# A change to a kernel

A Trainium2 kernel in raw Bass. Each change is traced through the code before it is run; then its result is given, and at the end why.

## The inputs

From the reference program:

~~~python
D_MODEL = 1024
BATCH = 1
SEQ = 256
DEPTH = 1
DEC_BATCH = 8
DEC_SEQ = 4
PAST_LEN = 2048
PAGE_SIZE = 128
N_META = 16
D_HG = D_MODEL // 2
HG_HEADS = 4
HG_DK = D_HG // HG_HEADS
HG_DV = D_HG // HG_HEADS
HG_CHUNK = 16
D_SSM = D_MODEL - D_HG
SSM_GROUP = 16
SSM_GROUPS = D_SSM // SSM_GROUP
SSM_STATE = 64
D_IN = 4 * D_HG + D_SSM
PEER_HEADS = 8
PEER_NKEYS = 128
PEER_EXPERTS = PEER_NKEYS * PEER_NKEYS
PEER_TOPK = 16
PEER_DHALF = 128
PEER_BLOCK = 256
DN_ALPHA = (2.0 * DEPTH) ** 0.25
DN_BETA = (8.0 * DEPTH) ** -0.25
LN_EPS = 1e-5
RMS_EPS = 1e-6
kernel_name = 'hymba_hgrn2_s5_peer_step'
F32 = jnp.float32
~~~

The reference program's inputs, by name, type and shape:

~~~text
x_prompt: float32 [1, 256, 1024]
x_sample: float32 [8, 4, 1024]
state_hgrn: float32 [1, 8, 4, 128, 128]
state_ssm_re: float32 [1, 8, 32, 64]
state_ssm_im: float32 [1, 8, 32, 64]
meta_tokens: float32 [16, 1024]
ln_emb_g: float32 [1024]
ln_emb_b: float32 [1024]
lb_logits: float32 [2, 512]
w_in: float32 [1, 1024, 2560]
b_in: float32 [1, 2560]
hg_norm_g: float32 [1, 512]
ssm_a_re: float32 [1, 32, 64]
ssm_a_im: float32 [1, 32, 64]
ssm_log_dt: float32 [1, 32]
ssm_b_re: float32 [1, 32, 64, 16]
ssm_b_im: float32 [1, 32, 64, 16]
ssm_c_re: float32 [1, 32, 16, 64]
ssm_c_im: float32 [1, 32, 16, 64]
ssm_d: float32 [1, 512]
w_glu: float32 [1, 512, 512]
b_glu: float32 [1, 512]
w_out: float32 [1, 1024, 1024]
ln1_g: float32 [1, 1024]
ln1_b: float32 [1, 1024]
peer_w_q: float32 [1, 1024, 2048]
peer_keys: float32 [1, 8, 2, 128, 128]
peer_u: float32 [1, 16384, 1024]
peer_v: float32 [1, 16384, 1024]
ln2_g: float32 [1, 1024]
ln2_b: float32 [1, 1024]
~~~

## The kernel

This version passes the check below. Parts that the changes do not touch are left out, as marked.

~~~python
from contextlib import ExitStack
import concourse.bass as bass
from concourse import mybir
from concourse.alu_op_type import AluOpType as ALU
ACT = mybir.ActivationFunctionType
F32 = mybir.dt.float32
F32R = mybir.dt.float32r
U8 = mybir.dt.uint8
U32 = mybir.dt.uint32
AX = mybir.AxisListType.X
P = 128
D = 1024
DC = D // P
META, SEQ, NB, NS = 16, 256, 8, 4
NPROMPT = META + SEQ
NSAMP = NB * NS
NT = NPROMPT + NSAMP
TILES = [(0, 128), (128, 128), (256, 48)]
T2P = 16
HEADS = 4
DHG = 512
NPAIR = 16
SC = 4
NCH = NT // SC
NCP = NPROMPT // SC
PH = 8
# ... lines 27 to 32 stand in the diff
LOWEST = -3.4028234663852886e38
# ... lines 34 to 39 left out
for _name, _n in (("bq", 4), ("bf", 4), ("bu", 4), ("bglu", 4), ("lb0", 4), ("lb1", 4), ("are", 16),
                  ("aim", 16), ("ldt", 16), ("d", 16), ("h0", 2 * NPAIR * NB)):
# ... lines 42 to 48 stand in the diff
        ARENA = 16512
        def at(name, first, shape, dt=F32):
            return nc.alloc_sbuf_tensor_at(name, shape, dt, offset=ARENA + 4 * first)
        def sem(name):
            return ctx.enter_context(nc.semaphore(name))
        bank = [ctx.enter_context(nc.psum_tensor(f"bank{i}", [P, 512], F32)) for i in range(8)]
# ... lines 55 to 64 stand in the diff
        pool_tmp = at("pool_tmp", 19872, [P, 4, 256])
        v_tok = at("v_tok", 17824, [P, 3, DHG])
        gate = at("gate", 19360, [P, 3, DHG])
        keysT = at("keysT", 17824, [P, 2 * PH, NK])
        toep = at("toep", 20896, [P, NPAIR, P])
        rows_ln1 = at("rows_ln1", 20896, [P, 2, D])
# ... lines 71 to 90 left out
        x_tok = at("x_tok", 36864, [P, 3, D])
        ident = at("ident", 39936, [P, P])
        iota = at("iota", 40064, [P, P])
# ... lines 94 to 112 left out
        store = at("store", 0, [P, NK, NP])
        xw = at("xw", 40192, [P, 2, DC, NP], F32R)
        raw = at("raw", 44800, [P, 4, D])
        parts = at("parts", 48896, [P, 4, 2, D // 2], F32R)
        idx_f = at("idx_f", 30688, [P, 3, 3, P])
        SPLIT = 80
# ... lines 119 to 125 left out
        tk_ab = at("tk_ab", 32480, [P, 2, 2, TOPK], U32)
# ... lines 127 to 139 stand in the diff
        y_t = at("y_t", 0, [P, DC, NT])
        rows_ln2 = at("rows_ln2", 2432, [P, 2, D])
# ... lines 142 to 150 left out
        stats = vec(36)
        mv = vec(6)
        rstd = vec(6)
        lbv = vec(24)
        rms = vec(12)
        JOBS = [("xT", t, i) for t in range(3) for i in range(2)]
# ... lines 157 to 163 left out
        for h in LEVELS:
            JOBS += [("att", h, t) for t in level_tiles(h)]
            if h == 0:
                JOBS += [("y", b) for b in range(3)]
        JOBS += [("kend", t) for t in range(3)]
# ... lines 169 to 178 stand in the diff
        ps_read = [sem(f"ps_read{i}") for i in range(8)]
# ... lines 180 to 191 stand in the diff
        masks_sem = sem("masks_sem")
# ... lines 193 to 199 left out
        rows1_sem = sem("rows1_sem")
        s0_sem = sem("s0_sem")
        out_sem = sem("out_sem")
        uv_landed = [sem(f"uv_landed{i}") for i in range(4)]
        dch, ach, pch = sem("vector_chain"), sem("scalar_chain"), sem("gpsimd_chain")
        ln_var = sem("ln_var")
        ln_std = sem("ln_std")
        x0_ready = sem("x0_ready")
# ... lines 208 to 239 left out
        glu_s = sem("glu_s")
        x1_ready = sem("x1_ready")
        xw_ready = sem("xw_ready")
# ... lines 243 to 245 left out
        hi_ready = sem("hi_ready")
        lo_ready = sem("lo_ready")
# ... lines 248 to 254 stand in the diff
        wlo_ready = sem("wlo_ready")
        zero_ready = sem("zero_ready")
        yT_ready = sem("yT_ready")
        yj_full = sem("yj_full")
        yj_read = sem("yj_read")
        rows2_sem = sem("rows2_sem")
        y_out_ready = sem("y_out_ready")
# ... lines 262 to 266 left out
            def link(ins):
                count[0] += 1
                ins.then_inc(s, 1)
                eng.wait_ge(s, count[0])
# ... lines 271 to 288 left out
        def mask(h, t):
# ... lines 290 to 292 left out
            else:
# ... lines 294 to 302 stand in the diff
        a_bar = (ar, ai)
# ... lines 304 to 318 stand in the diff
            def load_w(n):
                if n >= 2:
                    computed(sp, *W_LAST[n - 2])
                w, c0 = w_groups[n]
                sp.dma_start(w_ring[:, n % 2, :, :],
                             w[:, c0:c0 + 512].rearrange("(c p) e -> p c e", p=P)).then_inc(w_loaded[n % 2], 16)
# ... lines 325 to 327 left out
            sp.dma_start(rows_v[:, 0:2, :].rearrange("p a b -> p (a b)"),
                         rows_in[2, :].partition_broadcast(P)).then_inc(rowsv_sem, 16)
            sp.dma_start(rows_v[:, 2, :], rows_in[7, 0:DHG].partition_broadcast(P)).then_inc(rowsv_sem, 16)
# ... lines 331 to 350 left out
            for i in range(2):
                sp.dma_start(rows_ln1[:, i, :], rows_in[3 + i, :].partition_broadcast(P)).then_inc(rows1_sem, 16)
# ... lines 353 to 355 left out
            sp.dma_start(keysT[:, :, :], keys_t).then_inc(keys_sem, 16)
            sp.wait_ge(fins_ready, 1)
            sp.dma_start(ssm_out, fins[:, :, :, :].rearrange("p a b c -> p (a b c)")).then_inc(out_sem, 16)
            evacuated(sp, "S", 2)
            sp.dma_start(hg_prompt.rearrange("h k v -> k h v"), s_prompt[:, :, :]).then_inc(out_sem, 16)
# ... lines 361 to 378 stand in the diff
            sp.dma_start(y_prompt[0:112, :], x_tok[META:P, 0, :]).then_inc(out_sem, 16)
            sp.wait_ge(y_out_ready, 2)
            sp.dma_start(y_prompt[112:240, :], x_tok[:, 1, :]).then_inc(out_sem, 16)
            sp.wait_ge(y_out_ready, 3)
            sp.dma_start(y_prompt[240:256, :], x_tok[0:T2P, 2, :]).then_inc(out_sem, 16)
            sp.dma_start(y_sample, x_tok[T2P:48, 2, :]).then_inc(out_sem, 16)
            sp.wait_ge(out_sem, 16 * 14)
        @block.tensor
        def _(pe):
            def begin(*name):
                n = J[name]
                if n >= 8:
                    pe.wait_ge(ps_read[n % 8], n // 8)
                return bank[n % 8]
            mm = nc.tensor.matmul
# ... lines 394 to 398 left out
            def x_transposes(kind, t):
                t0, n = TILES[t]
                for i in range(2):
                    transposes((kind, t, i), [(x_tok[:n, t, (4 * i + c) * P:(4 * i + c + 1) * P], n)
                                              for c in range(4)])
# ... lines 404 to 407 left out
            def weights(n):
                pe.wait_ge(w_loaded[n % 2], 16 * (n // 2 + 1))
                return w_ring[:, n % 2, :, :]
# ... lines 411 to 528 left out
            for g in range(NB):
# ... lines 530 to 533 left out
                last.then_inc(ps_full, 1)
            pe.wait_ge(z_moved, 16 * 16)
            pe.wait_ge(wglu_sem, 16)
            for m in range(4):
                b = begin("glu", m)
                for c in range(4):
                    last = mm(b[:, 0:NT], wglu[:, c, m * P:(m + 1) * P],
                              z_t[:, c, :, :].rearrange("p j n -> p (j n)"), start=c == 0, stop=c == 3)
                last.then_inc(ps_full, 1)
# ... lines 543 to 623 stand in the diff
                for s in range(2):
# ... lines 625 to 631 stand in the diff
                                      skip_group_check=True)
                        if c % 4 == 3:
                            last.then_inc(parts_used, 1)
            pe.wait_ge(yT_ready, 1 + DC)
# ... lines 636 to 643 left out
        @block.scalar
# ... lines 645 to 652 stand in the diff
            A(mag, zr, ACT.Exp).then_inc(mag_ready, 1)
            act.wait_ge(lb_arg, 1)
            A(lbv[:, 0:8], lbv[:, 0:8], ACT.Exp).then_inc(lb_exp, 1)
            act.wait_ge(sin_arg, 1)
            A(sn, r_, ACT.Sin)
            A(cs, absr, ACT.Sin).then_inc(sin_ready, 1)
# ... lines 659 to 664 left out
            for m in range(4):
                computed(act, "u", m)
                b = bank_of("u", m)
                bias = col("bu")[:, m:m + 1]
# ... lines 669 to 722 left out
            A(rms[:, :], rms[:, :], ACT.Sqrt).then_inc(rms_ready, 1)
            for m in range(4):
                computed(act, "glu", m)
                b = bank_of("glu", m)
                readout(A(du[:, 4 * m:4 * m + 4, :].rearrange("p a n -> p (a n)"), b[:, 0:NT], ACT.Sigmoid,
                          bias=col("bglu")[:, m:m + 1]), "glu", m)
            for t, (t0, n) in enumerate(TILES):
# ... lines 730 to 827 stand in the diff
            link(V.tensor_tensor(zi, col("aim"), dt_, ALU.mult))
            link(V.tensor_scalar(kk_, zi, 0.15915494309189535, ROUND, ALU.mult, ALU.add))
            link(V.tensor_scalar(kk_, kk_, ROUND, None, ALU.subtract))
# ... lines 831 to 836 left out
            V.tensor_scalar(absr, t1, -1.0, 1.5707963267948966, ALU.mult, ALU.add).then_inc(sin_arg, 1)
            link(V.tensor_tensor(lbv[:, 20:24], col("lb0"), col("lb1"), ALU.max))
            V.tensor_tensor(lbv[:, 0:4], col("lb0"), lbv[:, 20:24], ALU.subtract)
            V.tensor_tensor(lbv[:, 4:8], col("lb1"), lbv[:, 20:24], ALU.subtract).then_inc(lb_arg, 1)
# ... lines 841 to 932 left out
                readout(V.tensor_tensor(gate[:n, t, :], bank_of("gate", t)[:n, :], rows_v[:n, 1, :], ALU.add),
                        "gate", t)
# ... lines 935 to 1008 left out
            for t, (t0, n) in enumerate(TILES):
# ... lines 1010 to 1012 left out
                V.tensor_tensor(o_tok[:n, t, :], o_tok[:n, t, :], gate[:n, t, :], ALU.mult).then_inc(og_ready, 1)
            for m in range(4):
                evacuated(dve, "glu", m)
                sg = du[:, 4 * m:4 * m + 4, :]
                V.tensor_tensor(ossm_t[:, m, 0:NPROMPT].rearrange("p (n j) -> p j n", j=SC),
# ... lines 1018 to 1033 stand in the diff
                    k = slice(8 * half, 8 * half + 8)
                    for s, v, ix in srcs:
# ... lines 1036 to 1039 left out
                    if half == 0:
                        link(last)
                        for s, v, ix in srcs:
# ... lines 1043 to 1049 stand in the diff
                    V.tensor_copy(tk_idxf[:n, :, :], tk_idx[:n, :, :])
                    link(V.tensor_tensor(tk_cand[:n, :, :, :],
                                         v[:, :, 0, :].unsqueeze(3).broadcast_to([n, 2, TOPK, TOPK]),
# ... lines 1053 to 1075 left out
            V.tensor_tensor(scv, scv, tk_sum[:, :].unsqueeze(2).broadcast_to([P, 24, TOPK]),
                            ALU.subtract).then_inc(tk_neg, 1)
            dve.wait_ge(tk_exp, 1)
            link(V.reduce_sum(tk_sum[:, :], scv, AX))
            link(V.reciprocal(tk_sum[:, :], tk_sum[:, :]))
            for t in range(3):
                V.tensor_tensor(idx_f[:, t, 2, :].rearrange("p (h k) -> p h k", k=TOPK), tk_sc[:, t, :, :],
# ... lines 1083 to 1121 stand in the diff
            for t, (t0, n) in enumerate(TILES):
                for i in range(2):
                    k = 2 * t + i
# ... lines 1125 to 1133 stand in the diff
            G = pool
            G.memset(w1[:, :, :, :, :, :].rearrange("p r a j g c -> p (r a j g c)"), 0.0).then_inc(zeroed, 1)
            G.memset(c_pow[:, :, :, :, :, :].rearrange("p r a t g c -> p (r a t g c)"), 0.0).then_inc(zeroed, 1)
            G.memset(toep[:, :, :].rearrange("p a s -> p (a s)"), 0.0).then_inc(zeroed, 1)
# ... lines 1138 to 1162 left out
            while size < NCP:
                done = 0
                count = min(size, NCP - size)
                while done < count:
                    n = min(14, count - done)
                    src = slice(done, done + n)
                    dst = slice(size + done, size + done + n)
# ... lines 1170 to 1179 left out
            G.memset(att[:, :, :, :].rearrange("p t h s -> p (t h s)"), 0.0).then_inc(zeroed, 1)
# ... lines 1181 to 1188 left out
            tot = pre[:, :, NPROMPT:NT].rearrange("p h (b j) -> p b h j", j=NS)[:, :, :, NS - 1:NS]
            for b in range(NB):
# ... lines 1191 to 1208 stand in the diff
           peer_u, peer_v, ln2_g, ln2_b):
    import numpy as np
    import concourse.bacc as bacc
    from concourse.bass_utils import run_bass_kernel_spmd
    def arr(a):
        return np.asarray(a)
# ... lines 1215 to 1232 left out
    rows = np.stack([arr(ln_emb_g), arr(ln_emb_b), b_in0[1024:2048], arr(ln1_g)[0], arr(ln1_b)[0],
# ... lines 1234 to 1237 left out
    last = [m & ((h < 4) | ((s < T2P) & (t < T2P))) for m, h in zip(full, (0, 1, 2, 4, 8))]
# ... lines 1239 to 1241 left out
    consts = np.concatenate([np.eye(P), np.tile(np.arange(P), (P, 1)), group[:, None] == np.arange(9)[None, :]],
                            axis=1).astype(np.float32)
# ... lines 1244 to 1252 stand in the diff
    outs = {"y_prompt": [SEQ, D], "y_sample": [NSAMP, D], "hg_prompt": [HEADS, P, P],
# ... lines 1254 to 1264 left out
~~~

## The check

Each version is built for the chip and then run in the instruction-level simulator with its race detector on. The run must end, and the outputs must be finite and agree with the reference within bounds. A version can fail by a data race, a semaphore race, a deadlock, NaN or inf, wrong values, a read of memory that it has not written, or a refusal by the build. The simulator fills memory that was never written with NaN and refuses most reads of bytes that still belong to an earlier tile.

## Change 1, to the kernel above

~~~diff
--- before.py
+++ after.py
@@ -27,6 +27,14 @@
 NK = 128
 TOPK = 16
 NP = NT - META
+PTILES = [(0, 128), (128, 128), (256, 32)]
+QB = 2 * PH
+U_ROUND = QB // 4
+V_ROUND = U_ROUND + NK // 4
+ROUNDS = V_ROUND + NK // 4
+V_HALF = 8 * V_ROUND
+BY_ACT = 4
+BY_VEC = 8 - BY_ACT
 ALPHA = 2.0 ** 0.25
 LN_EPS = 1e-5
 RMS_EPS = 1e-6
@@ -42,7 +50,7 @@
     COLS[_name] = (sum(n for _, n in COLS.values()), _n)
 NCOLS = sum(n for _, n in COLS.values())
 def trunk(nc, x_prompt, x_sample, meta, state, cols_in, s5bc, rows_in, masks_in, consts_in,
-          w_in, w_glu, w_out, w_q, keys_t, uv,
+          w_in, w_glu, w_out, keys_t, blocks,
           y_prompt, y_sample, hg_prompt, hg_sample, ssm_out):
     ctx = ExitStack()
     with ctx:
@@ -55,10 +63,9 @@
         w_ring = at("w_ring", 0, [P, 2, DC, 512])
         x_t = at("x_t", 8192, [P, DC, NT])
         z_t = at("z_t", 8192, [P, 4, SC, NCH])
-        x1_t = at("x1_t", 8192, [P, DC, NT])
         c_pow = at("c_pow", 10656, [P, 2, NPAIR, 5, 2, 16])
         v_mask = at("v_mask", 10656, [48, 9, DHG])
-        q_peer = at("q_peer", 10656, [P, 2 * PH, NT])
+        q_peer = at("q_peer", 10656, [P, 2 * PH, NP])
         rows_v = at("rows_v", 15776, [P, 3, DHG])
         wglu = at("wglu", 15776, [P, 4, DHG])
         rows_emb = at("rows_emb", 17824, [P, 2, D])
@@ -127,13 +134,12 @@
         tk_abf = at("tk_abf", 32544, [P, 2, 2, TOPK])
         tk_cand = at("tk_cand", 32608, [P, 2, TOPK, TOPK])
         tk_eq = at("tk_eq", 33120, [P, 2, 2, TOPK, TOPK])
-        idx_t = at("idx_t", 40192, [P, 2, NT])
-        g_all = at("g_all", 40800, [P, NT])
-        g_hi = at("g_hi", 41104, [P, NT], F32R)
-        g_lo = at("g_lo", 41408, [P, NT])
-        hot1 = at("hot1", 41712, [P, 8, P], F32R)
-        hot_hi = at("hot_hi", 42736, [P, 8, P], F32R)
-        hot_lo = at("hot_lo", 43760, [P, 8, P], F32R)
+        idx_t = at("idx_t", 40192, [P, 3, NP])
+        hot1 = at("hot1", 41056, [P, 16, P])
+        hot2 = at("hot2", 43104, [P, 2, BY_VEC, P])
+        apart = at("apart", 44128, [P, BY_ACT, P])
+        hot_g = at("hot_g", 44800, [P, 16, P])
+        assert BY_VEC <= 4 and BY_ACT <= 5
         w_hi = at("w_hi", 40192, [P, 2, NP], F32R)
         w_lo = at("w_lo", 40768, [P, 2, NP], F32R)
         zero = at("zero", 41344, [P, 512])
@@ -169,10 +175,16 @@
         JOBS += [("o", 0), ("S", 0), ("o", 1), ("S", 1), ("o", 2), ("S", 2)]
         JOBS += [("Sb", b) for b in range(NB)]
         JOBS += [("glu", m) for m in range(4)] + [("oT", t) for t in range(3)]
-        JOBS += [("mix", t, i) for i in range(2) for t in range(3)]
-        JOBS += [("x1T", t, i) for t in range(3) for i in range(2)]
-        for g in range(4):
-            JOBS += [("Q", 4 * g + m) for m in range(4)] + [("sc", g, t) for t in range(3)]
+        for t in range(3):
+            JOBS += [("mix", t, i) for i in range(2)]
+            if t >= 1:
+                JOBS += [("x1T", t - 1, i) for i in range(2)]
+        JOBS += [("x1T", 2, i) for i in range(2)]
+        for m in range(QB):
+            JOBS += [("Q", m)]
+            if m % 4 == 0 and m > 0:
+                JOBS += [("sc", m // 4 - 1, t) for t in range(3)]
+        JOBS += [("sc", 3, t) for t in range(3)]
         J = {name: n for n, name in enumerate(JOBS)}
         assert len(J) == len(JOBS)
         ps_full = sem("ps_full")
@@ -180,12 +192,20 @@
         def bank_of(*name):
             return bank[J[name] % 8]
         def computed(eng, *name):
-            eng.wait_ge(ps_full, J[name] + 1)
+            if name[0] == "Q":
+                eng.wait_ge(parts_used, 4 + 2 * (name[1] + 1))
+            else:
+                eng.wait_ge(ps_full, sum(other[0] != "Q" for other in JOBS[:J[name] + 1]))
         def readout(ins, *name):
             ins.then_inc(ps_read[J[name] % 8], 1)
         def evacuated(eng, *name):
             eng.wait_ge(ps_read[J[name] % 8], J[name] // 8 + 1)
-        x_in = sem("x_in")
+        def x1_parts(t, i, a):
+            t0, n = TILES[t]
+            m = max(META - t0, 0)
+            return (bank_of("x1T", t, i)[:, 0:4 * n].rearrange("p (c n) -> p c n", n=n)[:, :, m:n],
+                    xw[:, a, 4 * i:4 * i + 4, t0 + m - META:t0 + n - META])
+        x_in = [sem(f"x_in{t}") for t in range(3)]
         cols_sem = sem("cols_sem")
         rows_sem = sem("rows_sem")
         consts_sem = sem("consts_sem")
@@ -248,7 +268,12 @@
         parts_used = sem("parts_used")
         gelu_done = sem("gelu_done")
         idxT_full = sem("idxT_full")
-        hot_ready = sem("hot_ready")
+        idxT_ready = sem("idxT_ready")
+        hot1_ready = sem("hot1_ready")
+        hot2_ready = sem("hot2_ready")
+        apart_ready = sem("apart_ready")
+        gate_act = sem("gate_act")
+        gate_pool = sem("gate_pool")
         hot_used = sem("hot_used")
         g_used = sem("g_used")
         whi_ready = sem("whi_ready")
@@ -294,9 +319,8 @@
                 m, w, n = masks[:48, 768 + k * 48:768 + (k + 1) * 48], 48, 48
             return m.unsqueeze(1).broadcast_to([n, HEADS, w])
         w_groups = [(w_in, 2048), (w_in, 512), (w_in, 0), (w_in, 1024), (w_in, 1536),
-                    (w_out, 0), (w_out, 512), (w_q, 0), (w_q, 512), (w_q, 1024), (w_q, 1536)]
-        W_LAST = [("u", 3), ("f", 3), ("q", 3), ("v", 2), ("gate", 2), ("mix", 2, 0), ("mix", 2, 1)]
-        W_LAST += [("Q", 4 * g + 3) for g in range(4)]
+                    (w_out, 0), (w_out, 512)]
+        W_LAST = [("u", 3), ("f", 3), ("q", 3), ("v", 2), ("gate", 2)]
         W_GROUP = {"u": 0, "f": 1, "q": 2, "v": 3, "gate": 4}
         (dt_, zr, zi, mag, sn, cs, ar, ai, kk_, r_, den, nr, t1, t2, cr, ci, p2r, p2i, a4r, a4i,
          m4, absr) = s5v
@@ -304,15 +328,15 @@
         block = ctx.enter_context(nc.Block())
         @block.sync
         def _(sp):
-            sp.dma_start(x_tok[0:META, 0, :], meta).then_inc(x_in, 16)
-            sp.dma_start(x_tok[META:P, 0, :], x_prompt[0:112, :]).then_inc(x_in, 16)
-            sp.dma_start(x_tok[:, 1, :], x_prompt[112:240, :]).then_inc(x_in, 16)
-            sp.dma_start(x_tok[0:T2P, 2, :], x_prompt[240:256, :]).then_inc(x_in, 16)
-            sp.dma_start(x_tok[T2P:48, 2, :], x_sample).then_inc(x_in, 16)
+            sp.dma_start(x_tok[0:META, 0, :], meta).then_inc(x_in[0], 16)
+            sp.dma_start(x_tok[META:P, 0, :], x_prompt[0:112, :]).then_inc(x_in[0], 16)
+            for i in range(2):
+                sp.dma_start(rows_emb[:, i, :], rows_in[i, :].partition_broadcast(P)).then_inc(rows_sem, 16)
+            sp.dma_start(x_tok[:, 1, :], x_prompt[112:240, :]).then_inc(x_in[1], 16)
+            sp.dma_start(x_tok[0:T2P, 2, :], x_prompt[240:256, :]).then_inc(x_in[2], 16)
+            sp.dma_start(x_tok[T2P:48, 2, :], x_sample).then_inc(x_in[2], 16)
             sp.dma_start(cols[:, :], cols_in).then_inc(cols_sem, 16)
             sp.dma_start(s5raw[:, :, :, :].rearrange("p a b c -> p (a b c)"), s5bc).then_inc(cols_sem, 16)
-            for i in range(2):
-                sp.dma_start(rows_emb[:, i, :], rows_in[i, :].partition_broadcast(P)).then_inc(rows_sem, 16)
             sp.dma_start(ident[:, :], consts_in[:, 0:P]).then_inc(consts_sem, 16)
             sp.dma_start(iota[:, :], consts_in[:, P:2 * P]).then_inc(consts_sem, 16)
             sp.dma_start(lane[:, :], consts_in[:, 2 * P:2 * P + 9]).then_inc(consts_sem, 16)
@@ -361,18 +385,21 @@
             for b in range(NB):
                 evacuated(sp, "Sb", b)
                 sp.dma_start(hg_sample[b].rearrange("h k v -> k h v"), s_samp[:, b, :, :]).then_inc(out_sem, 16)
-            for n in range(7, 11):
-                load_w(n)
             computed(sp, "mix", 2, 1)
             sp.wait_ge(out_sem, 16 * 10)
             for s in range(4):
-                sp.dma_start(raw[:, s, :], uv[s]).then_inc(uv_landed[s], 16)
-            with sp.Fori(0, 2 * NK // 4 - 1, 1) as i:
+                sp.dma_start(raw[:, s, :], blocks[s]).then_inc(uv_landed[s], 16)
+            def load_blocks(i):
                 for s in range(4):
                     sp.wait_ge(lo_ready, 8 * i + 2 * (s + 1))
-                    sp.dma_start(raw[:, s, :], uv[bass.ds(4 * i + (s + 4), 1)].squeeze(0)
+                    sp.dma_start(raw[:, s, :], blocks[bass.ds(4 * i + (s + 4), 1)].squeeze(0)
                                  ).then_inc(uv_landed[s], 16)
-            sp.wait_ge(parts_used, 4 * NK + 4)
+            with sp.Fori(0, V_ROUND, 1) as i:
+                load_blocks(i)
+            sp.wait_ge(zero_ready, 1)
+            with sp.Fori(V_ROUND, ROUNDS - 1, 1) as i:
+                load_blocks(i)
+            sp.wait_ge(parts_used, 8 * ROUNDS + 4)
             for i in range(2):
                 sp.dma_start(rows_ln2[:, i, :], rows_in[5 + i, :].partition_broadcast(P)).then_inc(rows2_sem, 16)
             sp.wait_ge(y_out_ready, 1)
@@ -543,81 +570,85 @@
             for t, (t0, n) in enumerate(TILES):
                 pe.wait_ge(og_ready, t + 1)
                 transposes(("oT", t), [(o_tok[:n, t, hd * P:(hd + 1) * P], n) for hd in range(HEADS)])
-            for i in range(2):
-                w = weights(5 + i)
-                for t, (t0, n) in enumerate(TILES):
-                    if i == 0:
-                        evacuated(pe, "oT", t)
-                    if i == 0 and t == 0:
-                        pe.wait_ge(glu_s, 4)
+            for t, (t0, n) in enumerate(TILES):
+                evacuated(pe, "oT", t)
+                if t == 0:
+                    pe.wait_ge(glu_s, 4)
+                for i in range(2):
+                    w = weights(5 + i)
                     b = begin("mix", t, i)
                     for c in range(DC):
                         src = ohg_t[:, c, t0:t0 + n] if c < 4 else ossm_t[:, c - 4, t0:t0 + n]
                         last = mm(b[:n, :], src, w[:, c, :], start=c == 0, stop=c == DC - 1)
                     last.then_inc(ps_full, 1)
-            for t in range(3):
-                pe.wait_ge(x1_ready, t + 1)
-                x_transposes("x1T", t)
+                if t >= 1:
+                    pe.wait_ge(x1_ready, t)
+                    x_transposes("x1T", t - 1)
+            pe.sem_inc(parts_used, 4)
+            pe.wait_ge(x1_ready, 3)
+            x_transposes("x1T", 2)
+            def block_product(b, half, low):
+                for c in range(DC):
+                    if c % 4 == 0:
+                        pe.wait_ge(lo_ready, low(c // 4))
+                    w = parts[:, (half + c // 4) % 4, :, (c % 4) * P:(c % 4 + 1) * P]
+                    for (a, x) in ((0, 0), (0, 1), (1, 0)):
+                        last = mm(b[:, 0:NP], w[:, a, :], xw[:, x, c, :],
+                                  start=(c == 0 and (a, x) == (0, 0)), stop=(c == DC - 1 and a == 1))
+                    if c % 4 == 3:
+                        last.then_inc(parts_used, 1)
             for t in range(3):
                 for i in range(2):
                     evacuated(pe, "x1T", t, i)
-            for g in range(4):
-                w = weights(7 + g)
-                for m in range(4):
-                    b = begin("Q", 4 * g + m)
-                    for c in range(DC):
-                        last = mm(b[:, 0:NT], w[:, c, m * P:(m + 1) * P], x1_t[:, c, :],
-                                  start=c == 0, stop=c == DC - 1)
-                    last.then_inc(ps_full, 1)
+            def key_products(g):
                 if g == 0:
                     pe.wait_ge(keys_sem, 16)
                 for m in range(4):
                     evacuated(pe, "Q", 4 * g + m)
-                for t, (t0, n) in enumerate(TILES):
+                for t, (t0, n) in enumerate(PTILES):
                     b = begin("sc", g, t)
                     for m in range(4):
                         last = mm(b[:n, m * P:(m + 1) * P], q_peer[:, 4 * g + m, t0:t0 + n],
                                   keysT[:, 4 * g + m, :], start=True, stop=True)
                     last.then_inc(ps_full, 1)
+            for m in range(QB):
+                block_product(begin("Q", m), 2 * m, lambda h: 2 * m + h + 1)
+                if m % 4 == 0 and m > 0:
+                    key_products(m // 4 - 1)
+            key_products(3)
             for k in range(8):
                 n = max(j for j in range(len(JOBS)) if j % 8 == k)
                 pe.wait_ge(ps_read[k], n // 8 + 1)
-            pe.wait_ge(xw_ready, 2)
-            pe.sem_inc(parts_used, 4)
             def u_blocks(i):
                 for s in range(4):
                     pe.wait_ge(gelu_done, 4 * i + (s + 1))
-                    for c in range(DC):
-                        if c % 4 == 0:
-                            pe.wait_ge(lo_ready, 8 * i + (2 * s + c // 4 + 1))
-                        w = parts[:, (2 * s + c // 4) % 4, :, (c % 4) * P:(c % 4 + 1) * P]
-                        for (a, x) in ((0, 0), (0, 1), (1, 0)):
-                            last = mm(bank[s][:, 0:NP], w[:, a, :], xw[:, x, c, :],
-                                      start=(c == 0 and (a, x) == (0, 0)), stop=(c == DC - 1 and a == 1))
-                        if c % 4 == 3:
-                            last.then_inc(parts_used, 1)
-            with pe.Fori(0, SPLIT // 4, 1) as i:
+                    block_product(bank[s], 2 * s, lambda h: 8 * i + (2 * s + h + 1))
+            with pe.Fori(U_ROUND, U_ROUND + SPLIT // 4, 1) as i:
                 u_blocks(i)
-            for t, (t0, n) in enumerate(TILES):
+            for t, (t0, n) in enumerate(PTILES):
                 pe.wait_ge(idx_ready, t + 1)
                 for a in range(3):
                     last = nc.tensor.transpose(bank[5 + t][:, a * n:(a + 1) * n], idx_f[:n, t, a, :], ident[:n, :n])
                 last.then_inc(idxT_full, 1)
-            with pe.Fori(SPLIT // 4, NK // 4, 1) as i:
+            with pe.Fori(U_ROUND + SPLIT // 4, V_ROUND, 1) as i:
                 u_blocks(i)
-            pe.wait_ge(gelu_done, NK + 4)
-            pe.sem_inc(hot_used, 8)
-            with pe.Fori(0, NP // 8, 1) as i:
-                for u in range(8):
-                    b = bank[3 + u // 4]
+            pe.wait_ge(gelu_done, 4 * V_ROUND + 4)
+            pe.sem_inc(hot_used, 16)
+            with pe.Fori(0, NP // 16, 1) as i:
+                for u in range(16):
+                    turn, v = u // 8, u % 8
                     if u % 4 == 0:
-                        pe.wait_ge(g_used, 2 * i + (u // 4 + 1))
-                    pe.wait_ge(hot_ready, 24 * i + 3 * (u + 1))
-                    mm(b[:, (u % 4) * P:(u % 4 + 1) * P], hot1[:, u, :], hot_hi[:, u, :], start=True, stop=False)
-                    mm(b[:, (u % 4) * P:(u % 4 + 1) * P], hot1[:, u, :], hot_lo[:, u, :], start=False,
-                       stop=True).then_inc(hot_used, 1)
+                        pe.wait_ge(g_used, 4 * i + (u // 4 + 1))
+                    if v == 0:
+                        pe.wait_ge(hot1_ready, 2 * i + (turn + 1))
+                    if v < BY_ACT:
+                        pe.wait_ge(gate_act, 2 * BY_ACT * i + (BY_ACT * turn + v + 2))
+                    else:
+                        pe.wait_ge(gate_pool, 2 * i + (turn + 3))
+                    mm(bank[1 + u // 4][:, (u % 4) * P:(u % 4 + 1) * P], hot1[:, u, :], hot_g[:, u, :],
+                       start=True, stop=True).then_inc(hot_used, 1)
             pe.wait_ge(zero_ready, 1)
-            pe.wait_ge(g_used, 2 + NP // 4)
+            pe.wait_ge(g_used, 4 + NP // 4)
             for k in range(8):
                 mm(bank[k][:, 0:NP], zero[0:1, 0:P], zero[0:1, 0:NP], start=True, stop=False, skip_group_check=True)
             with pe.Fori(0, NK // 2, 1) as i:
@@ -625,7 +656,7 @@
                     pe.wait_ge(wlo_ready, 2 * i + (s + 1))
                     for c in range(DC):
                         if c % 4 == 0:
-                            pe.wait_ge(lo_ready, 4 * i + (2 * NK + 2 * s + c // 4 + 1))
+                            pe.wait_ge(lo_ready, 4 * i + (V_HALF + 2 * s + c // 4 + 1))
                         for (a, w) in ((0, w_hi), (0, w_lo), (1, w_hi)):
                             vv = parts[:, 2 * s + c // 4, a, (c % 4) * P:(c % 4 + 1) * P]
                             last = mm(bank[c][:, 0:NP], vv, w[:, s, :], start=False, stop=False,
@@ -645,8 +676,19 @@
         def _(act):
             link = chain(act, ach)
             A = nc.scalar.activation
-            act.wait_ge(ln_var, 1)
-            A(rstd[:, 3:6], rstd[:, 0:3], ACT.Sqrt).then_inc(ln_std, 1)
+            def deviation(k, t):
+                n = TILES[t][1]
+                act.wait_ge(ln_var, 3 * k + t + 1)
+                A(rstd[:n, 3 + t:4 + t], rstd[:n, t:t + 1], ACT.Sqrt).then_inc(ln_std, 1)
+            def high_part(i, q):
+                s = q // 2
+                if q % 2 == 0:
+                    act.wait_ge(uv_landed[s % 4], 16 * i + 16 * (s // 4 + 1))
+                act.wait_ge(parts_used, 8 * i + (q + 1))
+                A(parts[:, q % 4, 0, :], raw[:, s % 4, (q % 2) * 512:(q % 2 + 1) * 512], ACT.Copy
+                  ).then_inc(hi_ready, 1)
+            for t in range(3):
+                deviation(0, t)
             act.wait_ge(cols_sem, 32)
             A(dt_, col("ldt"), ACT.Exp).then_inc(dt_ready, 1)
             act.wait_ge(zr_ready, 1)
@@ -730,98 +772,110 @@
                 computed(act, "oT", t)
                 readout(A(ohg_t[:, :, t0:t0 + n], bank_of("oT", t)[:, 0:4 * n].rearrange("p (h n) -> p h n", n=n),
                           ACT.Copy), "oT", t)
-            act.wait_ge(ln_var, 2)
-            A(rstd[:, 3:6], rstd[:, 0:3], ACT.Sqrt).then_inc(ln_std, 1)
-            for t, (t0, n) in enumerate(TILES):
+            deviation(1, 0)
+            for t, (t0, n) in enumerate(TILES):
+                if t < 2:
+                    deviation(1, t + 1)
                 for i in range(2):
+                    src, dst = x1_parts(t, i, 0)
                     computed(act, "x1T", t, i)
-                    readout(A(x1_t[:, 4 * i:4 * i + 4, t0:t0 + n],
-                              bank_of("x1T", t, i)[:, 0:4 * n].rearrange("p (c n) -> p c n", n=n), ACT.Copy),
-                            "x1T", t, i)
+                    A(dst, src, ACT.Copy).then_inc(xw_ready, 1)
+                if t == 1:
+                    for q in range(4):
+                        high_part(0, q)
             evacuated(act, "Sb", NB - 1)
             evacuated(act, "S", 2)
-            for g in range(4):
-                for m in range(4):
-                    computed(act, "Q", 4 * g + m)
-                    readout(A(q_peer[:, 4 * g + m, :], bank_of("Q", 4 * g + m)[:, 0:NT], ACT.Copy), "Q", 4 * g + m)
-                for t, (t0, n) in enumerate(TILES):
+            def read_scores(g):
+                for t, (t0, n) in enumerate(PTILES):
                     computed(act, "sc", g, t)
                     readout(A(scores[:n, t, 4 * g:4 * g + 4, :],
                               bank_of("sc", g, t)[:n, :].rearrange("p (m k) -> p m k", k=NK), ACT.Copy), "sc", g, t)
-            act.sem_inc(gelu_done, 4)
-            def high_part(i, q):
-                s = q // 2
-                if q % 2 == 0:
-                    act.wait_ge(uv_landed[s % 4], 16 * i + 16 * (s // 4 + 1))
-                act.wait_ge(parts_used, 8 * i + (q + 1))
-                A(parts[:, q % 4, 0, :], raw[:, s % 4, (q % 2) * 512:(q % 2 + 1) * 512], ACT.Copy
-                  ).then_inc(hi_ready, 1)
+            for m in range(QB):
+                high_part(m // 4, 2 * (m % 4) + 4)
+                high_part(m // 4, 2 * (m % 4) + 5)
+                computed(act, "Q", m)
+                readout(A(q_peer[:, m, :], bank_of("Q", m)[:, 0:NP], ACT.Copy), "Q", m)
+                if m % 4 == 0 and m > 0:
+                    read_scores(m // 4 - 1)
+            act.sem_inc(gelu_done, 4 + QB)
             def u_blocks(i):
                 for s in range(4):
                     high_part(i, 2 * s + 4)
                     high_part(i, 2 * s + 5)
                     act.wait_ge(parts_used, 8 * i + (2 * s + 6))
-                    A(store[:, bass.ds(4 * i + s, 1), :].squeeze(1), bank[s][:, 0:NP],
+                    A(store[:, bass.ds(4 * i + (s - QB), 1), :].squeeze(1), bank[s][:, 0:NP],
                       ACT.Gelu_apprx_tanh).then_inc(gelu_done, 1)
-            for q in range(4):
-                high_part(0, q)
-            with act.Fori(0, SPLIT // 4 - 4, 1) as i:
+            read_scores(3)
+            with act.Fori(U_ROUND, U_ROUND + SPLIT // 4 - 4, 1) as i:
                 u_blocks(i)
             act.wait_ge(tk_neg, 1)
             A(tk_sc[:, :, :, :], tk_sc[:, :, :, :], ACT.Exp).then_inc(tk_exp, 1)
-            with act.Fori(SPLIT // 4 - 4, SPLIT // 4, 1) as i:
+            with act.Fori(U_ROUND + SPLIT // 4 - 4, U_ROUND + SPLIT // 4, 1) as i:
                 u_blocks(i)
             act.wait_ge(idxT_full, 3)
-            with act.Fori(SPLIT // 4, NK // 4, 1) as i:
+            with act.Fori(U_ROUND + SPLIT // 4, V_ROUND, 1) as i:
                 u_blocks(i)
+            act.wait_ge(idxT_ready, 1)
+            act.sem_inc(gate_act, 1)
+            act.wait_ge(lo_ready, V_HALF + 4)
+            with act.Fori(0, NP // 16, 1) as i:
+                for turn in range(2):
+                    before = 2 * BY_ACT * i + BY_ACT * turn
+                    act.wait_ge(gate_act, before + 1)
+                    for v in range(BY_ACT):
+                        A(apart[:, v, :], iota[:, :], ACT.Abs, scale=-1.0,
+                          bias=idx_t[:, 1, bass.ds(16 * i + (8 * turn + v), 1)]).then_inc(apart_ready, 1)
+                    for v in range(BY_ACT):
+                        act.wait_ge(apart_ready, before + (v + 1))
+                        act.wait_ge(hot_used, 16 * i + (8 * turn + v + 1))
+                        A(hot_g[:, 8 * turn + v, :], apart[:, v, :], ACT.Relu, scale=-2.0,
+                          bias=idx_t[:, 2, bass.ds(16 * i + (8 * turn + v), 1)]).then_inc(gate_act, 1)
             act.wait_ge(zero_ready, 1)
             def w_high(i, s):
-                act.wait_ge(parts_used, 8 * i + (2 * NK + 2 * s + 2))
+                act.wait_ge(parts_used, 8 * i + (V_HALF + 2 * s + 2))
                 A(w_hi[:, s % 2, :], store[:, bass.ds(4 * i + s, 1), :].squeeze(1), ACT.Copy
                   ).then_inc(whi_ready, 1)
             w_high(0, 0)
             w_high(0, 1)
             with act.Fori(0, NK // 4 - 1, 1) as i:
                 for s in range(2, 6):
-                    high_part(i + NK // 4, 2 * s)
-                    high_part(i + NK // 4, 2 * s + 1)
+                    high_part(i + V_ROUND, 2 * s)
+                    high_part(i + V_ROUND, 2 * s + 1)
                     w_high(i, s)
             for s in range(2, 4):
-                high_part(2 * NK // 4 - 1, 2 * s)
-                high_part(2 * NK // 4 - 1, 2 * s + 1)
+                high_part(ROUNDS - 1, 2 * s)
+                high_part(ROUNDS - 1, 2 * s + 1)
                 w_high(NK // 4 - 1, s)
-            act.wait_ge(parts_used, 4 * NK + 4)
+            act.wait_ge(parts_used, 8 * ROUNDS + 4)
             act.wait_ge(yT_ready, 1)
             for c in range(0, DC, 2):
                 A(y_t[:, c, META:NT], bank[c][:, 0:NP], ACT.Copy).then_inc(yT_ready, 1)
-            act.wait_ge(ln_var, 3)
-            A(rstd[:, 3:6], rstd[:, 0:3], ACT.Sqrt).then_inc(ln_std, 1)
+            for t in range(3):
+                deviation(2, t)
         @block.vector
         def _(dve):
             link = chain(dve, dch)
             V = dve
-            def layer_norm(rows, k, ready):
-                for t, (t0, n) in enumerate(TILES):
-                    for i in range(2):
-                        last = V.bn_stats(stats[:n, 12 * t + 6 * i:12 * t + 6 * i + 6],
-                                          x_tok[:n, t, 512 * i:512 * (i + 1)])
-                    link(last)
-                    link(V.bn_aggr(mv[:n, 2 * t:2 * t + 2], stats[:n, 12 * t:12 * t + 12]))
-                    link(V.tensor_scalar(rstd[:n, t:t + 1], mv[:n, 2 * t + 1:2 * t + 2], LN_EPS, None, ALU.add))
-                V.tensor_copy(rstd[:, 3:6], rstd[:, 0:3]).then_inc(ln_var, 1)
-                dve.wait_ge(ln_std, k)
-                link(V.reciprocal(rstd[:, 3:6], rstd[:, 3:6]))
-                for t, (t0, n) in enumerate(TILES):
-                    x = x_tok[:n, t, :]
-                    link(V.tensor_scalar(x, x, mv[:n, 2 * t:2 * t + 1], rstd[:n, 3 + t:4 + t],
-                                         ALU.subtract, ALU.mult))
-                    link(V.tensor_tensor(x, x, rows[:n, 0, :], ALU.mult))
-                    V.tensor_tensor(x, x, rows[:n, 1, :], ALU.add).then_inc(ready, 1)
-            V.memset(rms[:, :], 1.0)
-            link(V.memset(rstd[:, :], 1.0))
-            dve.wait_ge(x_in, 80)
-            dve.wait_ge(rows_sem, 32)
-            layer_norm(rows_emb, 1, x0_ready)
+            def layer_norm(t, rows, k, rows_landed, ready):
+                n = TILES[t][1]
+                for i in range(2):
+                    last = V.bn_stats(stats[:n, 12 * t + 6 * i:12 * t + 6 * i + 6],
+                                      x_tok[:n, t, 512 * i:512 * (i + 1)])
+                link(last)
+                link(V.bn_aggr(mv[:n, 2 * t:2 * t + 2], stats[:n, 12 * t:12 * t + 12]))
+                V.tensor_scalar(rstd[:n, t:t + 1], mv[:n, 2 * t + 1:2 * t + 2], LN_EPS, None,
+                                ALU.add).then_inc(ln_var, 1)
+                dve.wait_ge(rows_landed, 32)
+                x = x_tok[:n, t, :]
+                link(V.scalar_tensor_tensor(x, x, mv[:n, 2 * t:2 * t + 1], rows[:n, 0, :], ALU.subtract, ALU.mult))
+                dve.wait_ge(ln_std, 3 * k + t + 1)
+                link(V.reciprocal(rstd[:n, 3 + t:4 + t], rstd[:n, 3 + t:4 + t]))
+                V.scalar_tensor_tensor(x, x, rstd[:n, 3 + t:4 + t], rows[:n, 1, :], ALU.mult,
+                                       ALU.add).then_inc(ready, 1)
+            link(V.memset(rms[:, :], 1.0))
+            for t in range(3):
+                dve.wait_ge(x_in[t], 16 if t == 1 else 32)
+                layer_norm(t, rows_emb, 0, rows_sem, x0_ready)
             dve.wait_ge(cols_sem, 32)
             dve.wait_ge(dt_ready, 1)
             V.tensor_tensor(zr, col("are"), dt_, ALU.mult).then_inc(zr_ready, 1)
@@ -1018,16 +1072,23 @@
                                 z_t[:, m, :, NB:NCH], sg[:, :, NB:NCH], ALU.mult)
                 V.tensor_tensor(ossm_t[:, m, NPROMPT:NT].rearrange("p (n j) -> p j n", j=SC),
                                 z_t[:, m, :, 0:NB], sg[:, :, 0:NB], ALU.mult).then_inc(glu_s, 1)
-            for i in range(2):
-                for t, (t0, n) in enumerate(TILES):
+            def x1_low(t):
+                for i in range(2):
+                    src, dst = x1_parts(t, i, 1)
+                    dve.wait_ge(xw_ready, 2 * t + i + 1)
+                    readout(V.tensor_tensor(dst, src, x1_parts(t, i, 0)[1].bitcast(F32), ALU.subtract), "x1T", t, i)
+            for t, (t0, n) in enumerate(TILES):
+                for i in range(2):
                     computed(dve, "mix", t, i)
                     xx = x_tok[:n, t, 512 * i:512 * (i + 1)]
                     readout(V.scalar_tensor_tensor(xx, xx, ALPHA, bank_of("mix", t, i)[:n, :], ALU.mult, ALU.add),
                             "mix", t, i)
-            for t in range(3):
-                evacuated(dve, "mix", t, 1)
-            dve.wait_ge(rows1_sem, 32)
-            layer_norm(rows_ln1, 2, x1_ready)
+                for i in range(2):
+                    evacuated(dve, "mix", t, i)
+                layer_norm(t, rows_ln1, 1, rows1_sem, x1_ready)
+                if t >= 1:
+                    x1_low(t - 1)
+            x1_low(2)
             link(V.memset(tk_sc[:, :, :, :], 0.0))
             def top16(n, srcs):
                 for half in range(2):
@@ -1043,7 +1104,7 @@
                             last = V.match_replace(s, v[:, k], s, LOWEST)
                     link(last)
             for g in range(4):
-                for t, (t0, n) in enumerate(TILES):
+                for t, (t0, n) in enumerate(PTILES):
                     evacuated(dve, "sc", g, t)
                     top16(n, [(scores[:n, t, 4 * g + m, :], tk_val[:n, m, :], tk_idx[:n, m, :]) for m in range(4)])
                     v = tk_val[:n, :, :].rearrange("p (h c) k -> p h c k", c=2)
@@ -1083,39 +1144,45 @@
                                 tk_sum[:, 8 * t:8 * t + 8].unsqueeze(2).broadcast_to([P, PH, TOPK]),
                                 ALU.mult).then_inc(idx_ready, 1)
             dve.wait_ge(idxT_full, 3)
-            dve.wait_ge(gelu_done, NK + 4)
-            for t, (t0, n) in enumerate(TILES):
-                b = bank[5 + t]
-                V.tensor_copy(idx_t[:, 0, t0:t0 + n], b[:, 0:n])
-                V.tensor_copy(idx_t[:, 1, t0:t0 + n], b[:, n:2 * n])
-                last = V.tensor_copy(g_all[:, t0:t0 + n], b[:, 2 * n:3 * n])
+            dve.wait_ge(gelu_done, 4 * V_ROUND + 4)
+            for t, (t0, n) in enumerate(PTILES):
+                last = V.tensor_copy(idx_t[:, :, t0:t0 + n],
+                                     bank[5 + t][:, 0:3 * n].rearrange("p (a n) -> p a n", n=n))
             link(last)
-            link(V.tensor_copy(g_hi[:, :], g_all[:, :]))
-            link(V.tensor_tensor(g_lo[:, :], g_all[:, :], g_hi[:, :].bitcast(F32), ALU.subtract))
-            V.sem_inc(g_used, 2)
-            g_hi32 = g_hi[:, :].bitcast(F32)
-            with V.Fori(0, NP // 8, 1) as i:
-                for u in range(8):
-                    dve.wait_ge(hot_used, 8 * i + (u + 1))
-                    tc = bass.ds(8 * i + (u + META), 1)
-                    V.tensor_scalar(hot1[:, u, :], iota[:, :], idx_t[:, 0, tc], None, ALU.is_equal).then_inc(hot_ready, 1)
-                    V.tensor_scalar(hot_hi[:, u, :], iota[:, :], idx_t[:, 1, tc], g_hi32[:, tc],
-                                    ALU.is_equal, ALU.mult).then_inc(hot_ready, 1)
-                    V.tensor_scalar(hot_lo[:, u, :], iota[:, :], idx_t[:, 1, tc], g_lo[:, tc],
-                                    ALU.is_equal, ALU.mult).then_inc(hot_ready, 1)
+            V.sem_inc(idxT_ready, 1)
+            V.sem_inc(g_used, 4)
+            def hots(i, turn):
+                dve.wait_ge(hot_used, 16 * i + 8 * (turn + 1))
+                V.tensor_tensor(hot1[:, 8 * turn:8 * turn + 8, :], iota[:, :].unsqueeze(1).broadcast_to([P, 8, P]),
+                                idx_t[:, 0, bass.ds(16 * i + 8 * turn, 8)].unsqueeze(2).broadcast_to([P, 8, P]),
+                                ALU.is_equal).then_inc(hot1_ready, 1)
+                dve.wait_ge(gate_pool, 2 * i + (turn + 1))
+                V.tensor_tensor(hot2[:, turn, :, :], iota[:, :].unsqueeze(1).broadcast_to([P, BY_VEC, P]),
+                                idx_t[:, 1, bass.ds(16 * i + (8 * turn + BY_ACT), BY_VEC)].unsqueeze(2)
+                                .broadcast_to([P, BY_VEC, P]), ALU.is_equal).then_inc(hot2_ready, 1)
+            def scale_store(i, turn):
                 for k in range(2):
-                    dve.wait_ge(hot_used, 8 * i + (8 + 4 * (k + 1)))
-                    st = store[:, :, bass.ds(8 * i + 4 * k, 4)]
-                    V.tensor_tensor(st, st, bank[3 + k][:, :].rearrange("p (t j) -> p j t", j=NK),
+                    dve.wait_ge(hot_used, 16 * i + (16 + 8 * turn + 4 * (k + 1)))
+                    st = store[:, :, bass.ds(16 * i + (8 * turn + 4 * k), 4)]
+                    V.tensor_tensor(st, st, bank[1 + 2 * turn + k][:, :].rearrange("p (t j) -> p j t", j=NK),
                                     ALU.mult).then_inc(g_used, 1)
-            dve.wait_ge(g_used, 2 + NP // 4)
+            hots(0, 0)
+            with V.Fori(0, NP // 16 - 1, 1) as i:
+                hots(i, 1)
+                scale_store(i, 0)
+                hots(i + 1, 0)
+                scale_store(i, 1)
+            hots(NP // 16 - 1, 1)
+            scale_store(NP // 16 - 1, 0)
+            scale_store(NP // 16 - 1, 1)
+            dve.wait_ge(g_used, 4 + NP // 4)
             V.memset(zero[:, :], 0.0).then_inc(zero_ready, 1)
             with V.Fori(0, NK // 2, 1) as i:
                 for s in range(2):
                     dve.wait_ge(whi_ready, 2 * i + (s + 1))
                     V.tensor_tensor(w_lo[:, s, :], store[:, bass.ds(2 * i + s, 1), :].squeeze(1),
                                     w_hi[:, s, :].bitcast(F32), ALU.subtract).then_inc(wlo_ready, 1)
-            dve.wait_ge(parts_used, 4 * NK + 4)
+            dve.wait_ge(parts_used, 8 * ROUNDS + 4)
             V.memset(y_t[:, :, 0:META], 0.0).then_inc(yT_ready, 1)
             for c in range(1, DC, 2):
                 V.tensor_copy(y_t[:, c, META:NT], bank[c][:, 0:NP]).then_inc(yT_ready, 1)
@@ -1125,9 +1192,8 @@
                     dve.wait_ge(yj_full, k + 1)
                     xx = x_tok[:n, t, 512 * i:512 * (i + 1)]
                     V.scalar_tensor_tensor(xx, xx, ALPHA, bank[k][:n, :], ALU.mult, ALU.add).then_inc(yj_read, 1)
-            dve.wait_ge(yj_read, 6)
-            dve.wait_ge(rows2_sem, 32)
-            layer_norm(rows_ln2, 3, y_out_ready)
+                dve.wait_ge(yj_read, 2 * (t + 1))
+                layer_norm(t, rows_ln2, 2, rows2_sem, y_out_ready)
         @block.gpsimd
         def _(pool):
             link = chain(pool, pch)
@@ -1191,18 +1257,30 @@
                 last = G.tensor_tensor(s_samp[:, b, :, :], s_samp[:, b, :, :],
                                        tot[:, b, :, :].broadcast_to([P, HEADS, P]), ALU.mult)
             last.then_inc(s0_scaled, 1)
-            for t in range(3):
-                for i in range(2):
-                    evacuated(pool, "x1T", t, i)
-            G.tensor_copy(xw[:, 0, :, :], x1_t[:, :, META:NT]).then_inc(xw_ready, 1)
-            pool.wait_ge(xw_ready, 1)
-            G.tensor_tensor(xw[:, 1, :, :], x1_t[:, :, META:NT], xw[:, 0, :, :].bitcast(F32),
-                            ALU.subtract).then_inc(xw_ready, 1)
-            with pool.Fori(0, 2 * NK // 4, 1) as i:
+            def low_part(i, q):
+                pool.wait_ge(hi_ready, 8 * i + (q + 1))
+                G.tensor_tensor(parts[:, q % 4, 1, :], raw[:, q // 2 % 4, (q % 2) * 512:(q % 2 + 1) * 512],
+                                parts[:, q % 4, 0, :].bitcast(F32), ALU.subtract).then_inc(lo_ready, 1)
+            with pool.Fori(0, V_ROUND, 1) as i:
                 for q in range(8):
-                    pool.wait_ge(hi_ready, 8 * i + (q + 1))
-                    G.tensor_tensor(parts[:, q % 4, 1, :], raw[:, q // 2, (q % 2) * 512:(q % 2 + 1) * 512],
-                                    parts[:, q % 4, 0, :].bitcast(F32), ALU.subtract).then_inc(lo_ready, 1)
+                    low_part(i, q)
+            for q in range(4):
+                low_part(V_ROUND, q)
+            pool.wait_ge(idxT_ready, 1)
+            pool.wait_ge(lo_ready, V_HALF + 4)
+            pool.sem_inc(gate_pool, 2)
+            with pool.Fori(0, NP // 16, 1) as i:
+                for turn in range(2):
+                    pool.wait_ge(hot2_ready, 2 * i + (turn + 1))
+                    pool.wait_ge(hot_used, 16 * i + 8 * (turn + 1))
+                    G.tensor_tensor(hot_g[:, 8 * turn + BY_ACT:8 * turn + 8, :], hot2[:, turn, :, :],
+                                    idx_t[:, 2, bass.ds(16 * i + (8 * turn + BY_ACT), BY_VEC)].unsqueeze(2)
+                                    .broadcast_to([P, BY_VEC, P]), ALU.mult).then_inc(gate_pool, 1)
+            with pool.Fori(V_ROUND, ROUNDS - 1, 1) as i:
+                for q in range(4, 12):
+                    low_part(i, q)
+            for q in range(4, 8):
+                low_part(ROUNDS - 1, q)
 def kernel(x_prompt, x_sample, state_hgrn, state_ssm_re, state_ssm_im, meta_tokens, ln_emb_g, ln_emb_b,
            lb_logits, w_in, b_in, hg_norm_g, ssm_a_re, ssm_a_im, ssm_log_dt, ssm_b_re, ssm_b_im,
            ssm_c_re, ssm_c_im, ssm_d, w_glu, b_glu, w_out, ln1_g, ln1_b, peer_w_q, peer_keys,
@@ -1244,9 +1322,10 @@
     arrays = {
         "x_prompt": arr(x_prompt)[0], "x_sample": arr(x_sample).reshape(NSAMP, D), "meta": arr(meta_tokens),
         "state": arr(state_hgrn)[0], "cols": cols, "s5bc": s5bc, "rows": rows, "masks": masks, "consts": consts,
-        "w_in": arr(w_in)[0], "w_glu": arr(w_glu)[0], "w_out": arr(w_out)[0], "w_q": arr(peer_w_q)[0],
+        "w_in": arr(w_in)[0], "w_glu": arr(w_glu)[0], "w_out": arr(w_out)[0],
         "keys": arr(peer_keys)[0].reshape(2 * PH, NK, P).transpose(2, 0, 1),
-        "uv": np.concatenate([arr(peer_u)[0].reshape(NK, NK, DC, P).transpose(1, 3, 2, 0).reshape(NK, P, D),
+        "blocks": np.concatenate([arr(peer_w_q)[0].reshape(DC, P, QB, P).transpose(2, 1, 0, 3).reshape(QB, P, D),
+                              arr(peer_u)[0].reshape(NK, NK, DC, P).transpose(1, 3, 2, 0).reshape(NK, P, D),
                               arr(peer_v)[0].reshape(NK, NK, D).transpose(1, 0, 2)]),
     }
     arrays = {f"in_{k}": np.ascontiguousarray(a) for k, a in arrays.items()}
~~~

### Trace

1. Hunks in order.
   - Constants: PTILES, QB=16, U_ROUND=4, V_ROUND=36, ROUNDS=68, V_HALF=288, BY_ACT=BY_VEC=4.
   - Inputs `w_q` and `uv` become `blocks` (16+128+128=272).
   - Buffers: `x1_t` goes, `q_peer` shrinks to NP=288 columns; `idx_t`, `hot1`, `hot2`, `apart`, `hot_g` are placed.
   - JOBS reorders mix/x1T and Q/sc. `computed` counts Q on `parts_used`. `x_in` becomes three semaphores.
   - New semaphores replace `hot_ready`. The weight ring stops at group 6.
   - SP loads blocks in two loops around `zero_ready`.
   - PE runs Q through `block_product`, and the gate matmuls use banks 1 to 4.
   - ACT does the deviation per tile, the high part of x1, and half of the gating.
   - DVE does layer_norm per tile, `x1_low`, and batched `hots`. Pool does low parts and the other gate half.

2. Placement, in words. `idx_t` 40192+864=41056; `hot1` +2048=43104; `hot2` +1024=44128; `apart` +512=44640; `xw` ends at 44800. `hot_g` spans 44800 to 46848, exactly raw slots 0 and 1. The whole group except `hot_g` lies on `xw`. Is `xw` dead by then? DVE's first write follows `dve.wait_ge(gelu_done, 4 * V_ROUND + 4)`=148; the count starts at 20 and gains 128, so all U products have been read. ACT and Pool wait for `idxT_ready`, raised after that. Closed.

3. Does `hot_g` hit live raw blocks? SP's first loop, i=0..35, leaves blocks 144..147 in raw. ACT's `high_part(35, 8..11)` has split slots 0 and 1 of round 36, and Pool does `low_part(V_ROUND, q)` for q=0..3. Both writers of `hot_g` wait `lo_ready` ≥ 292, which is the fourth of those. The next DMA into slot 0 would pass its lo_ready wait of 290 early, but `sp.wait_ge(zero_ready, 1)` holds it; the memset follows `g_used` 76, hence every gate matmul. Slots 2 and 3 lie above 46848.

4. Job order. PE issues mix0, mix1, x1T0, mix2, x1T1, x1T2, then Q0..Q4, sc0, Q5.., Q12, sc2, .. Q15, sc3. JOBS lists the same. `ps_full` is raised by all but Q, and `computed` counts only non-Q jobs. For Q, `4 + 2 * (m + 1)` matches two increments per block over the initial 4. One readout per job: x1T is counted only by DVE, whose read follows ACT's through `xw_ready` 2t+i+1.

5. Does the mix section deadlock? ACT takes deviation(1,0), deviation(1,1), x1T0. DVE ln 1 raises ln_var to 5, gets ln_std 5, then x1_low(0) needs xw_ready 2, which ACT gives. PE runs mix2 without waiting for x1_ready 2. ACT's deviation(1,2) then needs ln_var 6 from DVE after mix2; available. `high_part(0,0..3)` sits between x1T1 and x1T2: it needs `parts_used` 4, which PE raises before waiting x1_ready 3, and `uv_landed`, for which SP needs mix21 and ten output DMAs (1+1+8). No cycle.

6. Is `xw` free when x1T0 is split, before mix2 ends? Formerly it was written after every x1T. The tenants of 40192..44800 before that are in left-out lines, so whether `ohg_t`, `ossm_t` or the states lie there is not printed. The printed wait `computed(sp, "mix", 2, 1)` guards raw, and the out_sem wait guards it from state outputs. No printed line shows a clash; this stays an open risk. `parts` is written only after `uv_landed`, so after those same waits.

7. `x1_parts`: t=0 takes columns 16..128 to xw 0..112; t=1 to 112..240; t=2 to 240..288. Complete. PE waits for all six x1T evacuations before Q0.

8. Q rounds by hand. ACT m=0 splits halves 4,5 after `parts_used` 5 and 6, while PE uses halves 0,1 with lo_ready 1,2. m=4: high_part(1,4) needs 37-24=13, block 4's first half; PE ran Q4 before key_products(0). That waits for Q0..Q3 evacuated; ACT has done them. ACT's read_scores(0) then waits for sc0. Last: m=15 splits block 17. Layout: `reshape(DC,P,QB,P).transpose(2,1,0,3)` puts input row on the partition and c*128+output on the free axis, as `w[(c % 4) * P...]` reads it. A stop flag falls on c=7, a=1.

9. U rounds: i=4, s=0 waits gelu_done 17 (20 held); i=5 waits 21, the first gelu. Store index 4i+s-16 starts at 0 and ends at 127. The first 80 rows reach word 23040, below `idx_f` at 30688. q_peer and keysT are read by PE before U matmuls, so gelu's writes come later.

10. Gating counts. Initial: hot_used 16, g_used 4, gate_act 1, gate_pool 2.
    - hots(0,0) needs hot_used 8, hots(0,1) 16, hots(1,0) 24, the eighth matmul. hot2 slot 0 is reused at gate_pool 3, after product 0.
    - ACT: Relu v of turn raises gate_act to 8i+4turn+v+2, what PE waits for; `apart` is rewritten only after `before + 1`, all earlier Relus.
    - Its slot wait 16i+8turn+v+1 names the matmul that last read the slot.
    - PE bank 1 at i=1 waits g_used 5, the first scale_store; bank 3 waits 7. DVE reads banks 1,2 while PE writes 3,4.
    - Last: 18 trips, 288 matmuls, g_used 76; scale_store(17,1) waits 304=16+288.
    No engine waits on a later item of its own.

11. Does the ACT gate give the right number? `Abs(idx - iota)`, then `Relu(g - 2d)`. At a match it is g; otherwise d≥1 and g≤1 as a softmax weight, so it is 0. The Trainium skill's ScalarE page states out = func(scale*in + bias) with per-partition pointer bias, and lists abs and relu as filler in every set. hot1 and hot_g are both F32, so the old high/low pair is not needed. Pool touches only SBUF. Columns drop META consistently in idx_t, PTILES and store.

12. V half: high_part(36,4) waits parts_used 293, PE's first V half; w_high(0,2) waits 294, block 0 done. Loads end at block 4*66+7=271. Pool covers rounds 36 q4 to 67 q7. End 8*68+4=548=4+32+256+256. w_hi over idx_t is written after zero_ready.

13. layer_norm: rstd and mv columns are per tile and sliced to n, so nothing unwritten is read after the memset of rstd went. ln_var and ln_std reach 3k+t+1 in order. The x_in waits 32, 16, 32 are each the full sum. Reused rstd columns are ordered through ln_std and ln_var.

14. Weighing. The counts close throughout, with no fault on printed lines. The riskiest new access is `hot_g` over raw slots 0 and 1, closed by the `lo_ready` wait of 292 and `sp.wait_ge(zero_ready, 1)`. The remaining doubt is the earlier write of `xw` over unseen tenants while mix2 reads, which would show as a data race. The forecast is a pass.

Verdict before the run: it passes the check (chance of passing: 79 in 100).

### Result

The version passed the check.

## Why change 1 passed

A near version deadlocked:

~~~text
DeadlockException: Deadlock detected!
simulate(): machine quiescent with 15 timeline(s) still parked — deadlock:
  Core 0: ACT waits for DVE, DVE waits for ACT.
  The program has branches, so an instruction said to be still to come may never run.
  Core 0: ACT is stuck at I-2455 (Activation, kernel.py:686): ln_var (Sem134) is 5 and must be >= 6. DVE I-3745 (TensorSca
~~~

From that version to this one (the hunks that bear on the fault; 7 others are left out):

~~~diff
--- before.py
+++ after.py
@@ -681,8 +677,8 @@
             link = chain(act, ach)
             A = nc.scalar.activation
-            def deviation(k):
-                for t, (t0, n) in enumerate(TILES):
-                    act.wait_ge(ln_var, 3 * k + t + 1)
-                    A(rstd[:n, 3 + t:4 + t], rstd[:n, t:t + 1], ACT.Sqrt).then_inc(ln_std, 1)
+            def deviation(k, t):
+                n = TILES[t][1]
+                act.wait_ge(ln_var, 3 * k + t + 1)
+                A(rstd[:n, 3 + t:4 + t], rstd[:n, t:t + 1], ACT.Sqrt).then_inc(ln_std, 1)
             def high_part(i, q):
                 s = q // 2
@@ -776,6 +773,8 @@
                 readout(A(ohg_t[:, :, t0:t0 + n], bank_of("oT", t)[:, 0:4 * n].rearrange("p (h n) -> p h n", n=n),
                           ACT.Copy), "oT", t)
-            deviation(1)
-            for t, (t0, n) in enumerate(TILES):
+            deviation(1, 0)
+            for t, (t0, n) in enumerate(TILES):
+                if t < 2:
+                    deviation(1, t + 1)
                 for i in range(2):
                     src, dst = x1_parts(t, i, 0)
~~~

The easiest place to break is the ACT order around the second layer norm. DVE runs `layer_norm` for t=0 and t=1, which takes `ln_var` from 3 to 5, then `x1_low(0)`, which waits for `xw_ready` 1 and 2. Only after that does it handle mix 2 and raise `ln_var` to 6. ACT raises `xw_ready` in its x1T copies.

In this version ACT does `deviation(1, 0)`, then `deviation(1, t + 1)` at the head of the first two trips. Before copying x1T 0 it therefore needs only `ln_var` 5. The wait for 6 comes after both copies of tile 0, when DVE can get past `x1_low(0)`.

The near version called `deviation(1)`, whose loop waited for 4, 5 and 6 before any copy. Its message fits exactly: ACT is parked with `ln_var` 5 needing 6, and ACT and DVE wait for each other. The message breaks off at a DVE `TensorSca` instruction, which fits the `V.tensor_scalar` that raises `ln_var` and not the `V.tensor_tensor` of `x1_low`. DVE's own wait is not printed; by the code it is the `xw_ready` wait in `x1_low(0)`.

The rule comes from the code: each engine passes its own waits in order, so a wait must not precede an increment that its producer needs. The message confirms it.

The gating counts close as well: 304 is 16+288 and 76 is 4+72. The simulator pass settles nothing about the chip.

The trace in hindsight. The forecast was right. Step 5 decided it: it followed ACT through deviation(1,0), deviation(1,1) and the x1T 0 copies before deviation(1,2), and found no cycle. That is the order the near version lacked. Step 14 named `hot_g` over raw slots 0 and 1 as the riskiest access; the near run broke at the place step 5 closed. Step 6 left open whether `xw` is written over unseen tenants, because the lines are left out; the race detector's clean run settles that for the simulator.

To carry over. When a layer norm is split per tile and interleaved with another exchange between the same two engines, write out both engines' waits in order and check that neither waits for a count that the other raises only after an increment that the first has yet to give.
